# A change to a kernel

A Trainium2 kernel in raw Bass. Each change is traced through the code before it is run; then its result is given, and at the end why.

## The inputs

From the reference program:

~~~python
D_MODEL = 1024
BATCH = 1
SEQ = 256
DEPTH = 2
N_MIXERS = 2
HEAD_DIM = 64
N_Q_HEADS = D_MODEL // HEAD_DIM
N_KV_HEADS = N_Q_HEADS // 4
GQA_GROUP = N_Q_HEADS // N_KV_HEADS
WINDOW = 128
BLOCK = 128
REL_BUCKETS = 32
REL_MAX_DIST = 128
QKV_DIM = (N_Q_HEADS + 2 * N_KV_HEADS) * HEAD_DIM
CHUNK = 128
D_FFN_SG = 6 * D_MODEL
D_GATE = D_FFN_SG // 2
N_SG_GROUPS = 8
SG_GROUP_DIM = D_GATE // N_SG_GROUPS
N_KEYS = 128
N_EXPERTS = N_KEYS * N_KEYS
PEER_HEADS = 8
PEER_TOPK = 16
D_KEY = 256
D_HALF = D_KEY // 2
TOKEN_CHUNK = 128
NORM_EPS = 1e-6
LN_EPS = 1e-5
N_ATTN_LAYERS = (DEPTH + N_MIXERS - 1) // N_MIXERS
N_SG_LAYERS = DEPTH // N_MIXERS
kernel_name = "hybrid_swa_gmlp_peer_encoder"
_drawn_inputs = setup_inputs
def setup_inputs(seed: int = 0) -> dict:
    key = jax.random.key(seed)
    ks = jax.random.split(key, 20)
    nrm = jax.random.normal
    f32 = jnp.float32
    return {
        "x": nrm(ks[0], (BATCH, SEQ, D_MODEL), f32),
        "rel_table": 0.5 * nrm(ks[1], (REL_BUCKETS, N_Q_HEADS), f32),
        "mix_norm_g": 1.0 + 0.05 * nrm(ks[2], (DEPTH, D_MODEL), f32),
        "attn_w_in": nrm(ks[3], (N_ATTN_LAYERS, D_MODEL, QKV_DIM), f32) * D_MODEL ** -0.5,
        "attn_w_out": nrm(ks[4], (N_ATTN_LAYERS, N_Q_HEADS * HEAD_DIM, D_MODEL), f32) * (N_Q_HEADS * HEAD_DIM) ** -0.5,
        "attn_sink": 0.5 * nrm(ks[5], (N_ATTN_LAYERS, N_Q_HEADS), f32),
        "sg_w_in": nrm(ks[6], (N_SG_LAYERS, D_MODEL, D_FFN_SG), f32) * D_MODEL ** -0.5,
        "sg_ln_g": 1.0 + 0.05 * nrm(ks[7], (N_SG_LAYERS, D_GATE), f32),
        "sg_ln_b": 0.02 * nrm(ks[8], (N_SG_LAYERS, D_GATE), f32),
        "sg_w_spatial": nrm(ks[9], (N_SG_LAYERS, N_SG_GROUPS, CHUNK, CHUNK), f32) * CHUNK ** -0.5,
        "sg_b_spatial": 1.0 + 0.02 * nrm(ks[10], (N_SG_LAYERS, N_SG_GROUPS, CHUNK), f32),
        "sg_w_out": nrm(ks[11], (N_SG_LAYERS, D_GATE, D_MODEL), f32) * D_GATE ** -0.5,
        "ffn_norm_g": 1.0 + 0.05 * nrm(ks[12], (DEPTH, D_MODEL), f32),
        "peer_w_query": nrm(ks[13], (DEPTH, D_MODEL, PEER_HEADS * D_KEY), f32) * D_MODEL ** -0.5,
        "peer_sub_keys": nrm(ks[14], (DEPTH, PEER_HEADS, 2, N_KEYS, D_HALF), f32) * D_HALF ** -0.5,
        "peer_down": nrm(ks[15], (DEPTH, N_EXPERTS, D_MODEL), f32) * D_MODEL ** -0.5,
        "peer_up": nrm(ks[16], (DEPTH, N_EXPERTS, D_MODEL), f32) * PEER_HEADS ** -0.5,
        "final_norm_g": 1.0 + 0.05 * nrm(ks[17], (D_MODEL,), f32),
    }
def setup_inputs(seed=0):
    import zlib
    import numpy as np
    out = dict(_drawn_inputs(seed))
    spreads = {}
    factors = {}
    for name, (base, spread) in spreads.items():
        noise = np.random.default_rng([zlib.crc32(name.encode()), seed]).standard_normal(out[name].shape)
        drawn = base * np.exp(spread * noise) if base else spread * noise
        out[name] = __import__('jax').numpy.asarray(drawn.astype(out[name].dtype))
    for name, factor in factors.items():
        out[name] = (out[name] * factor).astype(out[name].dtype)
    return out
~~~

## The kernel

This version passes the check below. Parts that the changes do not touch are left out, as marked.

~~~python
from contextlib import ExitStack
import numpy as np
import concourse.bass as bass
from concourse import mybir
F32 = mybir.dt.float32
F32R = mybir.dt.float32r
BF16 = mybir.dt.bfloat16
U16 = mybir.dt.uint16
U32 = mybir.dt.uint32
ALU = mybir.AluOpType
ACT = mybir.ActivationFunctionType
AX = mybir.AxisListType
P = 128
D = 1024
T = 256
TT = T // P
KD = D // P
DEPTH = 2
HEADS, DH = 16, 64
PAIRS = HEADS // 2
# ... lines 21 to 23 left out
FT = FF // P
PH, TOPK, NK = 8, 16, 128
ITEMS = TT * PH
WIDE, NARROW = 4, 4
CAND = WIDE * TOPK + (TOPK - WIDE) * NARROW
HALF = NK // 2
SLOT = 7
# ... lines 31 to 37 stand in the diff
LOWEST = -3.0e38
GROUP = 4
RAW = 4
SPLIT = 4
AHEAD = 2
# ... lines 43 to 64 left out
def build(nc, x, attn_units, sg_units, query_units, down_units, up_units, sub_keys, rel_table, bucket_map, sink,
# ... lines 66 to 69 left out
    with ExitStack() as ctx:
        def sb(name, shape, dt=F32):
            return ctx.enter_context(nc.sbuf_tensor(name, shape, dt))
        def sem(name):
            return ctx.enter_context(nc.semaphore(name))
        x_hi = sb("x_hi", [P, KD, T], F32R)
        x_lo = sb("x_lo", [P, KD, T], F32R)
        raw = [sb(f"raw{s}", [P, D]) for s in range(RAW)]
        w_hi = [sb(f"w_hi{s}", [P, D], F32R) for s in range(SPLIT)]
        w_lo = [sb(f"w_lo{s}", [P, D], F32R) for s in range(SPLIT)]
        l_hi = [sb(f"l_hi{s}", [P, T], F32R) for s in range(GROUP)]
        l_lo = [sb(f"l_lo{s}", [P, T], F32R) for s in range(GROUP)]
        ident = sb("ident", [P, P])
# ... lines 83 to 90 left out
        gains = sb("gains", [P, 2 * DEPTH, KD])
        stat = sb("stat", [P, 8, 2])
# ... lines 93 to 97 left out
        HI = HALF * T
# ... lines 99 to 102 left out
        scaled = part(HI + 8192, TT * D).rearrange("p (t d) -> p t d", t=TT)
# ... lines 104 to 153 left out
            return product, same
        gain_row = part(HI + 10240, D)
        psum = ctx.enter_context(nc.psum_tensor("psum", [P, 8, 512], F32))
        y = [psum[:, 2 * t:2 * t + 2, :] for t in range(TT)]
# ... lines 158 to 163 stand in the diff
        used = sem("used")
        p1_read = sem("p1_read")
        l_hi_done = sem("l_hi_done")
        l_lo_done = sem("l_lo_done")
        x_landed = sem("x_landed")
        y_done = sem("y_done")
        h_done = sem("h_done")
# ... lines 171 to 175 left out
        gain_landed = sem("gain_landed")
        made = sem("made")
        ms_done = sem("ms_done")
        rstd_done = sem("rstd_done")
        scaled_done = sem("scaled_done")
        turned = sem("turned")
        xh_done = sem("xh_done")
        xl_done = sem("xl_done")
# ... lines 184 to 212 left out
        added = [[sem(f"added{n}_{t}") for t in range(TT)] for n in range(DEPTH)]
# ... lines 214 to 219 left out
        out_done = sem("out_done")
        out_stored = sem("out_stored")
        unit0, p10 = [], []
        at, pt = 0, 0
        for layer in range(DEPTH):
# ... lines 225 to 227 left out
            at = e["up"] + NK
# ... lines 229 to 233 left out
        l0 = [dict(mix=0, up=PAIRS), dict(mix=PAIRS + NK, up=PAIRS + NK + FT)]
        block = ctx.enter_context(nc.Block())
        @block.sync
        def _(sp):
            def load(n, source, i=0):
                if not (isinstance(i, int) and n < RAW):
                    sp.wait_ge(lo_done, i * GROUP + (n - RAW + 1))
                sp.dma_start(raw[n % RAW][:, :], source).then_inc(landed[n % RAW], 16)
            def stream(first, count, source):
# ... lines 243 to 248 left out
                with sp.Fori(start, passes) as i:
                    for c in range(GROUP):
                        load(first + c, source(i, c), i)
            def rows(a):
                return lambda i, c: a[bass.ds(i * GROUP + c, 1)].rearrange("o p n -> (o p) n")
            for t in range(TT):
                sp.dma_start(h[:, t, :], x[t * P:(t + 1) * P, :]).then_inc(x_landed, 16)
            sp.dma_start(table[0:BUCKETS, :], rel_table).then_inc(table_landed, 16)
            sp.dma_start(bucket_sb[0:BUCKETS + 1, :], bucket_map).then_inc(table_landed, 16)
            for layer in range(DEPTH):
                u = unit0[layer]
                stream(u["mix"], MIX_UNITS[layer], rows((attn_units, sg_units)[layer]))
                stream(u["query"], QUERY_UNITS, rows(query_units[layer]))
                stream(u["down"], NK, rows(down_units[layer]))
                def up_weights(c, i):
                    load(u["up"] + c, up_units[layer][:, bass.ds((i * GROUP + c) * D, D)], i)
                def up_gates(c, i):
                    sp.wait_ge(gated_up, i * GROUP + (layer * NK + c - G_TILES + 1))
                    sp.dma_start(g_t[c][:, :], gates[layer][bass.ds(i * GROUP + c, 1), :, :].rearrange("o p t -> (o p) t")
# ... lines 268 to 270 left out
                sp.wait_ge(added[layer][0], 16 * PH * TOPK)
                for c in range(GROUP):
                    sp.dma_start(g_t[c][:, 0:P], gates[layer][c, :, 0:P]).then_inc(g_landed[c], 16)
                sp.wait_ge(added[layer][1], 16 * PH * TOPK)
                for c in range(GROUP):
                    sp.dma_start(g_t[c][:, P:T], gates[layer][c, :, P:T]).then_inc(g_second[c], 16)
                with sp.Fori(1, NK // GROUP) as i:
# ... lines 278 to 287 stand in the diff
            pool.wait_ge(made, 1)
            pool.memset(neg_half[:, :], -0.5).then_inc(made, 1)
            pool.wait_ge(made, 2)
            pool.memset(table[BUCKETS:BUCKETS + 1, :], 1.0).then_inc(made, 1)
            pool.wait_ge(made, 3)
            pool.affine_select(out=ident[:, :], in_=ident[:, :], compare_op=ALU.not_equal, fill=1.0,
# ... lines 294 to 299 left out
            pool.dma_start(gains[:, :, :], mix_g).then_inc(const_landed, 16)
            pool.dma_start(sink_in, sink.partition_broadcast(P)).then_inc(const_landed, 16)
            n = [0]
            def root(t):
                n[0] += 1
                if n[0] > 1:
                    pool.wait_ge(rstd_done, n[0] - 1)
                pool.wait_ge(ms_done, n[0])
                pool.tensor_tensor(stat[:, 1, t], stat[:, 0, t], neg_half[:, t], ALU.pow).then_inc(rstd_done, 1)
            def roots():
                for t in range(TT):
                    root(slice(t, t + 1))
            def load_keys(layer):
                pool.dma_start(keys_t.rearrange("p n k -> p (n k)"), sub_keys[layer]).then_inc(keys_landed, 16)
            def clear(layer, chunks, at):
                for q in chunks:
                    pool.wait_ge(used, at(q))
# ... lines 317 to 338 left out
            pool.wait_ge(used, 8)
            load_keys(0)
            pool.wait_ge(made, 7)
            for layer in range(DEPTH):
                if layer == 0:
                    clear(0, range(NK // ZERO_UNITS), lambda q: 7 + 13 * q // 32)
                else:
                    roots()
                    at = unit0[1]["mix"]
# ... lines 348 to 351 left out
                pool.wait_ge(h_done, 4 * (2 * layer + 1))
                pool.dma_start(h_kept, h.rearrange("p t d -> p (t d)")).then_inc(h_stored, 16)
                scatter(layer)
                up = unit0[layer]["up"]
                if layer == 0:
                    at = up + HALF
                    for q in range(4):
                        c = slice(q * FF // 4, (q + 1) * FF // 4)
                        for where, what in ((g_bc[:, c], ln_g[c].partition_broadcast(P)),
# ... lines 361 to 363 left out
                            pool.wait_ge(used, at)
                            pool.dma_start(where, what).then_inc(sg_landed, 16)
                            at += 3
                    for q in range(4):
                        c = slice(q * FF // 4, (q + 1) * FF // 4)
                        pool.wait_ge(used, at)
                        pool.dma_start(bsp.rearrange("p j q -> p (j q)")[:, c], b_spatial[c].partition_broadcast(P)
                                       ).then_inc(sg_landed, 16)
                        at += 3
                    pool.wait_ge(used, up + KEYS_COLUMN + 16 * NK // T)
                    load_keys(1)
                for t in range(TT):
                    pool.wait_ge(used, up + H_COLUMN + (t + 1) * (D // T))
                    pool.dma_start(h[:, t, :], h_kept[:, t * D:(t + 1) * D]).then_inc(h_landed, 16)
                if layer:
                    pool.dma_start(gain_row, final_g.partition_broadcast(P)).then_inc(gain_landed, 16)
            roots()
        @block.scalar
        def _(act):
            def split_hi(n, i=0, group=GROUP):
                turns = group // RAW
                act.wait_ge(landed[n % RAW], i * (16 * turns) + 16 * (n // RAW + 1))
# ... lines 386 to 411 stand in the diff
            act.copy(bias_row_sb[0:HEADS, :], psum[0:HEADS, 0, :]).then_inc(bias_row_done, 1)
# ... lines 413 to 420 stand in the diff
                        split_hi(j + AHEAD)
                        act.wait_ge(used, j + 1)
                        act.copy(k_t[:, j, :], p1[0]).then_inc(p1_read, 1)
                    split_hi(2 + AHEAD)
                    split_hi(3 + AHEAD)
                    act.wait_ge(used, 4)
                    for t in range(TT):
                        act.copy(v_at[:, t, :], pg[t][:, 0:256]).then_inc(v_read, 1)
                    split_hi(4 + AHEAD)
                    def take_queries(j, unit, i=0):
                        act.wait_ge(used, i * GROUP + (unit + 1))
                        if j or not isinstance(i, int):
                            act.wait_ge(sc_done, i * 2 + j)
                        act.copy(q_back, p1[0].rearrange("p (b q) -> p b q", b=2)).then_inc(p1_read, 1)
# ... lines 435 to 440 left out
                    def take_turned(j, b, i=0):
                        act.wait_ge(pt_done, i * 4 + (2 * j + b + 1))
                        if not (j == 0 and isinstance(i, int)):
                            act.wait_ge(pv_done, i * 2 + j)
                        act.copy(prob_t[b][:, :, ::-1], psum[:, 5, :].rearrange("p (n q) -> p n q", n=4)
                                 ).then_inc(pt_read, 1)
                    take_queries(0, 4)
                    split_hi(5 + AHEAD)
# ... lines 449 to 451 left out
                    def pair(j, i=0):
# ... lines 453 to 466 left out
                        if uw:
                            act.wait_ge(used, i * GROUP + (uw + 1))
# ... lines 469 to 477 left out
                else:
                    with act.Fori(0, 3) as i:
                        for c in range(2):
                            for n in range(4):
                                split_hi(u["mix"] + 4 * c + n + AHEAD, i, 8)
                            act.wait_ge(used, i * 8 + (u["mix"] + 4 * c + 4))
                            for t in range(TT):
                                act.activation(v_sg[:, t, bass.ds(i * 1024 + 512 * c, 512)],
                                               psum[:, 2 * c + t, :], ACT.Gelu_apprx_tanh).then_inc(zv_read, 1)
                    m = u["mix"] + SG_V_UNITS
                    def tile(j, i=0):
                        first = j == 0 and isinstance(i, int)
                        un = m if first else m + 2 * j - 1
                        split_hi(un + AHEAD, i)
                        act.wait_ge(used, i * GROUP + (un + 1))
                        if not (first or (j == 1 and isinstance(i, int))):
                            act.wait_ge(gated_done, i * 2 + (j - 1))
                        act.activation(u_t[j % 2], p1[j % 2], ACT.Gelu_apprx_tanh).then_inc(p1_read, 1)
                        act.wait_ge(gated_done, i * 2 + (j + 1))
                        if not (first or (j == 1 and isinstance(i, int))):
                            act.wait_ge(used, i * GROUP + (m + 2 * j - 1))
                        act.copy(l_hi[j % 2][:, :], gated[j % 2]).then_inc(l_hi_done, 1)
                        if not first:
                            split_hi(m + 2 * j + AHEAD, i)
                    tile(0)
                    tile(1)
                    tile(2)
                    with act.Fori(0, (FT - 4) // 2) as i:
                        tile(3, i)
# ... lines 507 to 513 stand in the diff
                    act.activation(vals[:, item % 2, :], top1[:, item % 2, :], ACT.Exp, bias=least[:, item % 2:item % 2 + 1],
                                   accum_out=sums[:, item % 2:item % 2 + 1]).then_inc(exp_done, 1)
                def names(item):
                    t, head = item % TT, item // TT
                    act.wait_ge(found, ITEMS * layer + item + 1)
                    act.activation(ids2[:, :, :], chosen.rearrange("p (k o) -> p k o", o=1).broadcast_to([P, TOPK, 2]),
                                   ACT.Copy, scale=1.0 / T)
                    act.activation(ids[:, t, head, :], chosen, ACT.Copy, scale=1.0 / T)
                    act.activation(address[:, TOPK * item:TOPK * item + TOPK], chosen, ACT.Identity, bias=token[:, 0:1]
                                   ).then_inc(named, 1)
                for c in range(QUERY_UNITS):
                    split_hi(u["query"] + c + AHEAD)
                    act.wait_ge(used, u["query"] + c + 1)
                    act.copy(q_p[c % 2], p1[c % 2]).then_inc(p1_read, 1)
# ... lines 528 to 538 left out
                def evict(n, i=0, group=GROUP):
                    act.wait_ge(used, i * group + (u["down"] + n + 1))
                    act.activation(acts[:, bass.ds(i * group + n, 1), :], p1[n % 2].rearrange("p (o t) -> p o t", o=1),
# ... lines 542 to 552 left out
                def operand_hi(n, i=0):
                    act.wait_ge(gated_up, i * GROUP + (NK * layer + n + 1))
                    act.wait_ge(used, i * GROUP + (u["up"] + n - 3))
                    act.copy(l_hi[n % GROUP][:, :].rearrange("p (o t) -> p o t", o=1),
                             acts[:, bass.ds(i * GROUP + n, 1), :]).then_inc(l_hi_done, 1)
                for n in range(searched, NK):
# ... lines 559 to 561 left out
                    split_hi(u["down"] + n + AHEAD)
# ... lines 563 to 568 left out
                split_hi(u["up"] + 2)
                first_operand_hi(2)
                split_hi(u["up"] + 3)
# ... lines 572 to 575 left out
                split_hi(u["up"] + 4)
                operand_hi(4)
                split_hi(u["up"] + 5)
                with act.Fori(1, NK // GROUP - 1) as i:
# ... lines 580 to 591 stand in the diff
            def step(ins):
                own.inc(ins)
                dve.wait_ge(d, own.value())
            def split_lo(n, i=0, group=GROUP):
# ... lines 596 to 639 stand in the diff
                    step(dve.tensor_scalar(neg_sink, sink_in, -1.0, None, ALU.mult))
                norm_parts(2 * layer)
                if layer == 0:
                    for n in range(5):
                        split_lo(n + AHEAD)
                    dve.wait_ge(bias_landed, 16)
                    def scores_of(j, i=0):
                        own_pair = neg_sink[:, bass.ds(i * 4 + 2 * j, 2)]
                        dve.wait_ge(sc_done, i * 2 + (j + 1))
                        for b in range(2):
                            pr = prob[j % 2][b]
                            if not (j < 2 and isinstance(i, int)):
                                dve.wait_ge(pt_done, i * 4 + (2 * j - 3 + b))
                            step(dve.scalar_tensor_tensor(
                                out=pr, in0=psum[:, 6:8, T * b:T * b + T], scalar=DH ** -0.5,
                                in1=bias[:, bass.ds(i * 4 + 2 * j, 2), P * (1 - b):P * (1 - b) + T],
                                op0=ALU.mult, op1=ALU.add))
                            step(dve.tensor_reduce(sm[:, b, 0, :], pr, AX.X, ALU.max))
                            step(dve.scalar_tensor_tensor(out=sm[:, b, 1, :], in0=sm[:, b, 0, :], scalar=-1.0, in1=own_pair,
                                                          op0=ALU.mult, op1=ALU.min))
                            dve.tensor_tensor(sm[:, b, 3, :], sm[:, b, 1, :], own_pair, ALU.subtract).then_inc(nm_done, 1)
# ... lines 661 to 669 left out
                    def pair(j, i=0):
# ... lines 671 to 680 left out
                        dve.tensor_tensor(l_lo[0][:, :], pv, l_hi[0][:, :].bitcast(F32), ALU.subtract
                                          ).then_inc(l_lo_done, 1)
# ... lines 683 to 695 left out
                else:
# ... lines 697 to 707 left out
                    dve.tensor_scalar(stat[:, 0, :], stat[:, 3:5, 1], LN_EPS, None, ALU.add).then_inc(ms_done, 1)
                    dve.wait_ge(rstd_done, 7)
# ... lines 710 to 730 left out
                    def tile(j, i=0, last=False):
                        first = j == 0 and isinstance(i, int)
                        s = j % 2
                        un = m if first else m + 2 * j - 1
                        split_lo(un + AHEAD, i)
                        dve.wait_ge(mixed, i * 2 + (j + 1))
                        if not (j < 2 and isinstance(i, int)):
                            dve.wait_ge(l_hi_done, i * 2 + (l0[1]["mix"] + j - 1))
                        step(dve.tensor_tensor(gated[s].rearrange("p (c q) -> p c q", c=TT),
                                               pg[s][:, 0:T].rearrange("p (c q) -> p c q", c=TT),
                                               bsp[:, bass.ds(i * 2 + j, 1), :].broadcast_to([P, TT, P]), ALU.add))
                        dve.wait_ge(p1_read, i * 2 + (p["mix"] + j + 1))
                        dve.tensor_tensor(gated[s], gated[s], u_t[s], ALU.mult).then_inc(gated_done, 1)
                        if not last:
                            centred = centre_v(j + 1, i)
                        dve.wait_ge(l_hi_done, i * 2 + (l0[1]["mix"] + j + 1))
                        dve.tensor_tensor(l_lo[s][:, :], gated[s], l_hi[s][:, :].bitcast(F32), ALU.subtract
                                          ).then_inc(l_lo_done, 1)
                        if not last:
                            scale_v(j + 1, centred, i)
                        if not first:
                            split_lo(m + 2 * j + AHEAD, i)
# ... lines 753 to 756 left out
                    with dve.Fori(0, (FT - 4) // 2) as i:
                        own.loop(i, 6)
                        tile(3, i)
                        tile(4, i)
# ... lines 761 to 768 stand in the diff
                    return own.value()
                def after(m):
                    dve.wait_ge(d, m)
                    dve.sem_inc(passed, 1)
# ... lines 773 to 798 left out
                def candidates(item, m):
                    first, second = top2[:, item % 2, 0, :], top2[:, item % 2, 1, :]
# ... lines 801 to 1005 left out
                def gate(n, i=0):
                    dve.wait_ge(g_landed[n % G_TILES], i * 16 + 16 * (layer * NK // G_TILES + n // G_TILES + 1))
                    a = acts[:, bass.ds(i * GROUP + n, 1), :]
                    dve.tensor_tensor(a, a, g_t[n % G_TILES][:, :].rearrange("p (o t) -> p o t", o=1), ALU.mult
                                      ).then_inc(gated_up, 1)
                def operand_lo(n, i=0):
                    dve.wait_ge(l_hi_done, i * GROUP + (l0[layer]["up"] + n + 1))
                    dve.tensor_tensor(l_lo[n % GROUP][:, :].rearrange("p (o t) -> p o t", o=1), acts[:, bass.ds(i * GROUP + n, 1), :],
                                      l_hi[n % GROUP][:, :].bitcast(F32).rearrange("p (o t) -> p o t", o=1), ALU.subtract).then_inc(l_lo_done, 1)
                def first_gate(n):
                    dve.wait_ge(g_landed[n], 16 * (layer * NK // G_TILES + 1))
                    dve.tensor_tensor(acts[:, n, 0:P], acts[:, n, 0:P], g_t[n][:, 0:P], ALU.mult).then_inc(gated_first, 1)
# ... lines 1018 to 1021 left out
                def second_gate(n):
                    dve.wait_ge(g_second[n], 16 * (layer + 1))
                    dve.tensor_tensor(acts[:, n, P:T], acts[:, n, P:T], g_t[n][:, P:T], ALU.mult).then_inc(gated_up, 1)
                def second_operand_lo(n):
                    dve.wait_ge(l_hi_done, l0[layer]["up"] + n + 1)
                    dve.tensor_tensor(l_lo[n][:, P:T], acts[:, n, P:T], l_hi[n][:, P:T].bitcast(F32), ALU.subtract
                                      ).then_inc(l_lo_done, 1)
# ... lines 1029 to 1033 left out
                split_lo(u["up"] + 2)
                first_operand_lo(2)
                split_lo(u["up"] + 3)
# ... lines 1037 to 1042 left out
                gate(4)
                split_lo(u["up"] + 4)
                gate(5)
                operand_lo(4)
                split_lo(u["up"] + 5)
                with dve.Fori(1, NK // GROUP - 1) as i:
                    for c in range(GROUP):
# ... lines 1050 to 1069 stand in the diff
                pe.matmul(out_ap, hi_s, hi_m, start=start, stop=False)
                pe.matmul(out_ap, hi_s, lo_m, start=False, stop=False)
                return pe.matmul(out_ap, lo_s, hi_m, start=False, stop=stop)
            def transposed(n, bank, read, i=0, group=GROUP, norm=None):
                s = n % SPLIT
                pe.wait_ge(lo_done, i * group + (n + 1))
                if read is not None:
# ... lines 1077 to 1083 stand in the diff
            def tile_rows(n, s_l, t, first, last):
                s = n % SPLIT
                tok = slice(t * P, t * P + P)
                for b in range(2):
                    col = slice(512 * b, 512 * b + 512)
                    ins = three(psum[:, 2 * t + b, :], l_hi[s_l][:, tok], l_lo[s_l][:, tok], w_hi[s][:, col], w_lo[s][:, col],
                                first, last)
                    if last and 2 * t + b < 3:
                        ins.then_inc(y_done, 1)
                return ins
            def rows(n, s_l, operands, first, last, i=0, group=GROUP):
                pe.wait_ge(lo_done, i * group + (n + 1))
# ... lines 1096 to 1112 stand in the diff
                      ).then_inc(bias_row_pe, 1)
            for layer in range(DEPTH):
                u, p = unit0[layer], p10[layer]
                norm_turn(2 * layer)
                if layer == 0:
                    transposed(0, 0, None, norm=0)
                    transposed(1, 0, 1)
                    for n in (2, 3):
                        pe.wait_ge(lo_done, n + 1)
                        for kk in range(4):
                            k = 4 * (n - 2) + kk
                            c = slice(256 * kk, 256 * kk + 256)
                            for t in range(TT):
                                tok = slice(t * P, t * P + P)
                                ins = three(pg[t][:, 0:256], x_hi[:, k, tok], x_lo[:, k, tok], w_hi[n][:, c], w_lo[n][:, c],
                                            k == 0, k == KD - 1)
                        ins.then_inc(used, 1)
                    transposed(4, 0, 2)
                    pe.wait_ge(v_read, TT)
                    def scores_of(j, i=0):
                        pe.wait_ge(p1_read, i * 2 + (j + 3))
                        if not (j == 0 and isinstance(i, int)):
                            pe.wait_ge(nm_done, i * 4 + 2 * j)
                        for b in range(2):
                            for hd in range(2):
                                rows64 = slice(DH * hd, DH * hd + DH)
# ... lines 1139 to 1151 left out
                    def pair(j, i=0):
# ... lines 1153 to 1156 left out
                        if uq:
                            if not (j == 0 and isinstance(i, int)):
                                pe.wait_ge(l_lo_done, i * 2 + j)
                            transposed(uq, 0, i * 2 + (j + 4), i)
                        turn(j, 1, i)
                        if uw:
                            rows(uw, 0, i * 2 + j, j == 1, False, i)
                        if uq:
                            pe.wait_ge(p1_read, i * 2 + (j + 5))
                        elif j:
                            pe.wait_ge(l_lo_done, j)
# ... lines 1168 to 1184 left out
                    rows(19, 0, PAIRS, False, True)
                else:
                    def v_columns(i):
                        for c in range(2):
# ... lines 1189 to 1195 stand in the diff
                                    for t in range(TT):
                                        tok = slice(t * P, t * P + P)
                                        ins = three(psum[:, 2 * c + t, :], x_hi[:, k, tok], x_lo[:, k, tok],
                                                    w_hi[s][:, col], w_lo[s][:, col], k == 0, k == KD - 1)
                                ins.then_inc(used, 1)
                            if c == 0 and not isinstance(i, int):
                                pe.wait_ge(zv_read, i * 4)
                            if c == 1:
                                pe.wait_ge(zv_read, i * 4 + 2)
                    v_columns(0)
# ... lines 1206 to 1215 stand in the diff
                        for t in range(TT):
# ... lines 1217 to 1226 stand in the diff
                        tile(3, i)
                        tile(4, i)
                    tile(FT - 1)
                    rows(m + 2 * FT - 1, (FT - 1) % 2, l0[1]["mix"] + FT, False, True)
                norm_turn(2 * layer + 1)
                def against_keys(c, i):
                    pe.wait_ge(p1_read, i * GROUP + (p["query"] + c + 1))
                    if not (isinstance(i, int) and layer == 0 and c < 2):
# ... lines 1235 to 1239 left out
                def queries(i):
                    for c in range(GROUP):
                        transposed(u["query"] + c, c % 2, i * GROUP + (p["query"] + c - 1), i,
                                   norm=2 * layer + 1 if isinstance(i, int) and c == 0 else None)
                        if isinstance(i, int) and c == 1:
# ... lines 1245 to 1256 left out
                o0 = l0[layer]["up"]
                for c in range(GROUP):
                    pe.wait_ge(lo_done, u["up"] + c + 1)
                    pe.wait_ge(l_lo_first, GROUP * layer + c + 1)
                    tile_rows(u["up"] + c, c, 0, c == 0, False)
                for c in range(GROUP):
                    pe.wait_ge(l_lo_done, o0 + c + 1)
                    tile_rows(u["up"] + c, c, 1, c == 0, False).then_inc(used, 1)
                with pe.Fori(1, NK // GROUP - 1) as i:
# ... lines 1266 to 1272 stand in the diff
    n = np.abs(rel)
    nf = np.maximum(n, 1).astype(np.float32)
    ratio = np.log(nf / np.float32(exact)).astype(np.float32) / np.float32(np.log(MAX_DIST / exact))
    large = np.minimum(exact + (ratio * np.float32(half - exact)).astype(np.int32), half - 1)
# ... lines 1277 to 1282 left out
def columns(w):
    return w.reshape(KD, P, -1, P).transpose(2, 1, 0, 3).reshape(-1, P, D)
def kernel(x, rel_table, mix_norm_g, attn_w_in, attn_w_out, attn_sink, sg_w_in, sg_ln_g, sg_ln_b, sg_w_spatial,
# ... lines 1286 to 1288 left out
    order = [8 * (j % 2) + 4 * s + j // 2 for j in range(PAIRS) for s in range(2)]
    w_in, w_out = np.asarray(attn_w_in)[0], np.asarray(attn_w_out)[0]
    wq = columns(w_in[:, :HEADS * DH].reshape(D, HEADS, DH)[:, order].reshape(D, D))
    wk = columns(w_in[:, D:D + 256])
    wv = w_in[:, D + 256:].reshape(2, 4, P, 256).transpose(0, 2, 1, 3).reshape(2, P, D)
    wo = w_out.reshape(HEADS, DH, D)[order].reshape(PAIRS, P, D)
# ... lines 1295 to 1307 left out
    gains = np.stack([mix_g, ffn_g], 1).reshape(2 * DEPTH, KD, P).transpose(2, 0, 1)
    w_sp = np.asarray(sg_w_spatial)[0].transpose(2, 0, 1)
    arrays = dict(
# ... lines 1311 to 1317 left out
        gains=gains,
# ... lines 1319 to 1324 left out
    for layer in range(DEPTH):
# ... lines 1326 to 1341 left out
~~~

## The check

Each version is built for the chip and then run in the instruction-level simulator with its race detector on. The run must end, and the outputs must be finite and agree with the reference within bounds. A version can fail by a data race, a semaphore race, a deadlock, NaN or inf, wrong values, a read of memory that it has not written, or a refusal by the build. The simulator fills memory that was never written with NaN and refuses most reads of bytes that still belong to an earlier tile.

## Change 1, to the kernel above

~~~diff
--- before.py
+++ after.py
@@ -31,7 +31,7 @@
 SLOTS_FROM = 2
 FIRST_ITEMS = 3
 ZERO_UNITS = 4
-FILL = 26
+FILL = 16
 G_TILES = 4
 RMS_EPS, LN_EPS = 1e-6, 1e-5
 MASKED = -1.0e30
@@ -158,6 +158,8 @@
         p1 = [psum[:, 4 + s, 0:T] for s in range(2)]
         pv = psum[:, 4, T:2 * T]
         pg = [psum[:, 6 + s, :] for s in range(2)]
+        def turn_at(t, k):
+            return psum[:, 4 + 2 * t + k // 4, P * (k % 4):P * (k % 4) + P]
         landed = [sem(f"landed{s}") for s in range(RAW)]
         hi_done = sem("hi_done")
         lo_done = sem("lo_done")
@@ -278,10 +280,11 @@
                     for c in range(GROUP):
                         up_weights(c, i)
                         up_gates(c, i)
-            for t in range(TT):
-                sp.wait_ge(out_done, t + 1)
-                sp.dma_start(out[t * P:(t + 1) * P, :], scaled[:, t, :]).then_inc(out_stored, 16)
-            sp.wait_ge(out_stored, 16 * TT)
+            for q in range(2 * TT):
+                t, cols = q // 2, slice(D // 2 * (q % 2), D // 2 * (q % 2) + D // 2)
+                sp.wait_ge(out_done, q + 1)
+                sp.dma_start(out[t * P:(t + 1) * P, cols], scaled[:, t, cols]).then_inc(out_stored, 16)
+            sp.wait_ge(out_stored, 16 * 2 * TT)
         @block.gpsimd
         def _(pool):
             pool.memset(ident[:, :], 0.0).then_inc(made, 1)
@@ -386,26 +389,28 @@
                 if not (isinstance(i, int) and n < SPLIT):
                     act.wait_ge(used, i * group + (n - SPLIT + 1))
                 act.copy(w_hi[n % SPLIT][:, :], raw[n % RAW][:, :]).then_inc(hi_done, 1)
-            def squares(z):
+            def squares_first(z):
                 if z == 0:
                     act.wait_ge(x_landed, 16 * TT)
                 else:
                     act.wait_ge(h_done, 4 * (z - 1) + 2)
                 act.activation(scaled[:, 0, :], h[:, 0, :], ACT.Square, scale=D ** -0.5, accum_out=stat[:, 2, 0:1]
                                ).then_inc(sq_done, 1)
+            def squares_second(z):
                 if z:
                     act.wait_ge(h_done, 4 * (z - 1) + 3)
                 act.activation(scaled[:, 1, 0:D // 2], h[:, 1, 0:D // 2], ACT.Square, scale=D ** -0.5,
                                accum_out=stat[:, 2, 1:2]).then_inc(sq_done, 1)
             def norm_parts(z):
-                for b in range(KD // 2):
-                    act.wait_ge(turned, 4 * z + b + 1)
-                    for k in (2 * b, 2 * b + 1):
-                        ins = act.activation(x_hi[:, k, :], psum[:, 4 + b, T * (k % 2):T * (k % 2) + T], ACT.Copy,
-                                             scale=gains[:, z, k:k + 1])
-                    ins.then_inc(xh_done, 1)
+                for t in range(TT):
+                    for k in range(KD):
+                        if k % 4 == 0:
+                            act.wait_ge(turned, 4 * z + 2 * t + k // 4 + 1)
+                        act.activation(x_hi[:, k, t * P:t * P + P], turn_at(t, k), ACT.Copy,
+                                       scale=gains[:, z, k:k + 1]).then_inc(xh_done, 1)
             act.preload_act_table(ACT.Exp)
-            squares(0)
+            squares_first(0)
+            squares_second(0)
             for n in range(AHEAD):
                 split_hi(n)
             act.wait_ge(bias_row_pe, 1)
@@ -413,8 +418,6 @@
             act.wait_ge(const_landed, 32)
             for layer in range(DEPTH):
                 u, p = unit0[layer], p10[layer]
-                if layer:
-                    squares(2 * layer)
                 norm_parts(2 * layer)
                 if layer == 0:
                     for j in range(2):
@@ -507,7 +510,8 @@
                         tile(4, i)
                     tile(FT - 1)
                     split_hi(m + 2 * FT - 1 + AHEAD)
-                squares(2 * layer + 1)
+                squares_first(2 * layer + 1)
+                squares_second(2 * layer + 1)
                 norm_parts(2 * layer + 1)
                 def exponentials(item):
                     act.wait_ge(shifted, ITEMS * layer + item + 1)
@@ -580,12 +584,17 @@
                     for c in range(GROUP):
                         split_hi(u["up"] + c + AHEAD, i)
                         operand_hi(c + 1, i)
-                for n in range(NK - GROUP, NK):
-                    if layer < DEPTH - 1 or n < NK - AHEAD:
-                        split_hi(u["up"] + n + AHEAD)
-                    if n < NK - 1:
-                        operand_hi(n + 1)
-            squares(2 * DEPTH)
+                split_hi(u["up"] + NK - 2)
+                operand_hi(NK - 3)
+                split_hi(u["up"] + NK - 1)
+                operand_hi(NK - 2)
+                operand_hi(NK - 1)
+                if layer < DEPTH - 1:
+                    split_hi(u["up"] + NK)
+                squares_first(2 * layer + 2)
+                if layer < DEPTH - 1:
+                    split_hi(u["up"] + NK + 1)
+                squares_second(2 * layer + 2)
         @block.vector
         def _(dve):
             own = Count(d)
@@ -596,44 +605,58 @@
                 dve.wait_ge(hi_done, i * group + (n + 1))
                 dve.tensor_tensor(w_lo[n % SPLIT][:, :], raw[n % RAW][:, :], w_hi[n % SPLIT][:, :].bitcast(F32),
                                   ALU.subtract).then_inc(lo_done, 1)
-            def norm(z, scale):
-                order = 2 * z + (1 if z > 2 else 0)
+            def halves(t):
+                return [(t, slice(D // 2 * b, D // 2 * b + D // 2)) for b in range(2)]
+            def norm_first(z):
                 dve.wait_ge(sq_done, 2 * z + 1)
                 dve.tensor_scalar(stat[:, 0, 0:1], stat[:, 2, 0:1], RMS_EPS, None, ALU.add).then_inc(ms_done, 1)
+            def norm_second(z):
                 step(dve.tensor_tensor_reduce(scaled[:, 1, D // 2:], h[:, 1, D // 2:], h[:, 1, D // 2:], 1.0 / D, 0.0,
                                               ALU.mult, ALU.add, stat[:, 6, 1:2]))
                 dve.wait_ge(sq_done, 2 * z + 2)
                 dve.scalar_tensor_tensor(out=stat[:, 0, 1:2], in0=stat[:, 2, 1:2], scalar=RMS_EPS, in1=stat[:, 6, 1:2],
                                          op0=ALU.add, op1=ALU.add).then_inc(ms_done, 1)
+            def rooted(z, t):
+                dve.wait_ge(rstd_done, 2 * z + (1 if z > 2 else 0) + t + 1)
+            def norm(z):
+                norm_first(z)
+                norm_second(z)
                 for t in range(TT):
-                    dve.wait_ge(rstd_done, order + t + 1)
-                    scale(t)
+                    rooted(z, t)
+                    to_scaled(t)
             def to_scaled(t):
-                dve.tensor_scalar(scaled[:, t, :], h[:, t, :], stat[:, 1, t:t + 1], None, ALU.mult
-                                  ).then_inc(scaled_done, 1)
+                for t, cols in halves(t):
+                    dve.tensor_scalar(scaled[:, t, cols], h[:, t, cols], stat[:, 1, t:t + 1], None, ALU.mult
+                                      ).then_inc(scaled_done, 1)
+            def to_out(t):
+                for t, cols in halves(t):
+                    dve.scalar_tensor_tensor(out=scaled[:, t, cols], in0=h[:, t, cols], scalar=stat[:, 1, t:t + 1],
+                                             in1=gain_row[:, cols], op0=ALU.mult, op1=ALU.mult).then_inc(out_done, 1)
             def norm_parts(z):
-                for b in range(KD // 2):
-                    dve.wait_ge(xh_done, 4 * z + b + 1)
-                    for k in (2 * b, 2 * b + 1):
-                        ins = dve.scalar_tensor_tensor(out=x_lo[:, k, :], in0=psum[:, 4 + b, T * (k % 2):T * (k % 2) + T],
-                                                       scalar=gains[:, z, k:k + 1], in1=x_hi[:, k, :].bitcast(F32),
+                for t in range(TT):
+                    for k in range(KD):
+                        tok = slice(t * P, t * P + P)
+                        dve.wait_ge(xh_done, TT * KD * z + KD * t + k + 1)
+                        ins = dve.scalar_tensor_tensor(out=x_lo[:, k, tok], in0=turn_at(t, k),
+                                                       scalar=gains[:, z, k:k + 1], in1=x_hi[:, k, tok].bitcast(F32),
                                                        op0=ALU.mult, op1=ALU.subtract)
-                    ins.then_inc(xl_done, 1)
-            def residual(n, last_unit):
-                for q in range(4):
-                    t, cols = q // 2, slice(D // 2 * (q % 2), D // 2 * (q % 2) + D // 2)
+                        if t == TT - 1:
+                            ins.then_inc(xl_done, 1)
+            def residual(n, t, last_unit):
+                for b, (t, cols) in enumerate(halves(t)):
+                    q = 2 * t + b
                     if q < 3:
                         dve.wait_ge(y_done, 3 * n + q + 1)
                     else:
                         dve.wait_ge(used, last_unit)
                     dve.tensor_tensor(h[:, t, cols], psum[:, q, :], h[:, t, cols], ALU.add).then_inc(h_done, 1)
-                dve.wait_ge(h_done, 4 * n + 4)
+                dve.wait_ge(h_done, 4 * n + 2 * t + 2)
             dve.wait_ge(x_landed, 16 * TT)
             dve.wait_ge(made, 7)
             for layer in range(DEPTH):
                 u, p = unit0[layer], p10[layer]
-                norm(2 * layer, to_scaled)
                 if layer == 0:
+                    norm(0)
                     for n in range(AHEAD):
                         split_lo(n)
                     dve.wait_ge(const_landed, 32)
@@ -761,8 +784,9 @@
                         own.end((FT - 4) // 2)
                     tile(FT - 1, 0, True)
                     split_lo(m + 2 * FT - 1 + AHEAD)
-                residual(2 * layer, u["query"])
-                norm(2 * layer + 1, to_scaled)
+                for t in range(TT):
+                    residual(2 * layer, t, u["query"])
+                norm(2 * layer + 1)
                 norm_parts(2 * layer + 1)
                 def mark(ins):
                     own.inc(ins)
@@ -1050,20 +1074,33 @@
                         gate(c + 2, i)
                         operand_lo(c + 1, i)
                         split_lo(u["up"] + c + AHEAD, i)
-                for n in range(NK - GROUP, NK):
-                    if n < NK - 2:
-                        gate(n + 2)
-                    if n < NK - 1:
-                        operand_lo(n + 1)
-                    if layer < DEPTH - 1 or n < NK - AHEAD:
-                        split_lo(u["up"] + n + AHEAD)
+                gate(NK - 2)
+                operand_lo(NK - 3)
+                split_lo(u["up"] + NK - 2)
+                gate(NK - 1)
+                operand_lo(NK - 2)
+                split_lo(u["up"] + NK - 1)
+                operand_lo(NK - 1)
                 dve.wait_ge(h_landed, 16 * TT * (layer + 1))
-                residual(2 * layer + 1, u["up"] + NK)
-            dve.wait_ge(gain_landed, 16)
-            def to_out(t):
-                dve.scalar_tensor_tensor(out=scaled[:, t, :], in0=h[:, t, :], scalar=stat[:, 1, t:t + 1], in1=gain_row,
-                                         op0=ALU.mult, op1=ALU.mult).then_inc(out_done, 1)
-            norm(2 * DEPTH, to_out)
+                z = 2 * layer + 2
+                residual(z - 1, 0, u["up"] + NK)
+                if layer < DEPTH - 1:
+                    split_lo(u["up"] + NK)
+                norm_first(z)
+                rooted(z, 0)
+                if layer < DEPTH - 1:
+                    to_scaled(0)
+                    split_lo(u["up"] + NK + 1)
+                else:
+                    dve.wait_ge(gain_landed, 16)
+                    to_out(0)
+                residual(z - 1, 1, u["up"] + NK)
+                norm_second(z)
+                rooted(z, 1)
+                if layer < DEPTH - 1:
+                    to_scaled(1)
+                else:
+                    to_out(1)
         @block.tensor
         def _(pe):
             def three(out_ap, hi_s, lo_s, hi_m, lo_m, start, stop):
@@ -1077,7 +1114,7 @@
                     pe.wait_ge(p1_read, read)
                 for k in range(KD):
                     if norm is not None:
-                        pe.wait_ge(xl_done, 4 * norm + k // 2 + 1)
+                        pe.wait_ge(xl_done, KD * norm + k + 1)
                     w = slice(k * P, k * P + P)
                     ins = three(p1[bank], w_hi[s][:, w], w_lo[s][:, w], x_hi[:, k, :], x_lo[:, k, :], k == 0, k == KD - 1)
                 ins.then_inc(used, 1)
@@ -1096,17 +1133,21 @@
                 pe.wait_ge(l_lo_done, operands)
                 tile_rows(n, s_l, 0, first, last)
                 tile_rows(n, s_l, 1, first, last).then_inc(used, 1)
+            def fill():
+                for k in range(FILL):
+                    pe.transpose(psum[:, 7, P * (k % 4):P * (k % 4) + P], x_lo[:, k % KD, P:T].bitcast(F32), ident[:, :])
             def norm_turn(z):
-                if z:
-                    for k in range(FILL):
-                        pe.transpose(psum[:, 7, P * (k % 4):P * (k % 4) + P], x_lo[:, k % KD, 0:P].bitcast(F32), ident[:, :])
+                if z % 2:
+                    fill()
                 for t in range(TT):
-                    pe.wait_ge(scaled_done, TT * z + t + 1)
                     for k in range(KD):
-                        at = T * (k % 2) + P * t
-                        ins = pe.transpose(psum[:, 4 + k // 2, at:at + P], scaled[:, t, k * P:(k + 1) * P], ident[:, :])
-                        if t == TT - 1 and k % 2:
+                        if k % 4 == 0:
+                            pe.wait_ge(scaled_done, 4 * z + 2 * t + k // 4 + 1)
+                        ins = pe.transpose(turn_at(t, k), scaled[:, t, k * P:(k + 1) * P], ident[:, :])
+                        if k % 4 == 3:
                             ins.then_inc(turned, 1)
+                    if z == 2 and t == 0:
+                        fill()
             pe.wait_ge(made, 4)
             pe.wait_ge(table_landed, 32)
             pe.matmul(psum[0:HEADS, 0, :], table[0:BUCKETS + 1, :], bucket_sb[0:BUCKETS + 1, :], start=True, stop=True
@@ -1189,7 +1230,7 @@
                             for n in range(4):
                                 s = (u["mix"] + 4 * c + n) % SPLIT
                                 pe.wait_ge(lo_done, i * 8 + (u["mix"] + 4 * c + n + 1))
-                                pe.wait_ge(xl_done, 4 * 2 + n + 1)
+                                pe.wait_ge(xl_done, KD * 2 + 2 * n + 2)
                                 for kk in range(2):
                                     k = 2 * n + kk
                                     col = slice(512 * kk, 512 * kk + 512)
@@ -1206,10 +1247,7 @@
                     with pe.Fori(1, SG_V_UNITS // 8) as i:
                         v_columns(i)
                     m = u["mix"] + SG_V_UNITS
-                    def tile(j, i=0):
-                        first = j == 0 and isinstance(i, int)
-                        un = m if first else m + 2 * j - 1
-                        transposed(un, j % 2, (p["mix"] + j - 1) + i * 2, i)
+                    def mix(j, i=0):
                         pe.wait_ge(vn_done, i * 2 + (j + 1))
                         if not (j < 2 and isinstance(i, int)):
                             pe.wait_ge(gated_done, i * 2 + (j - 1))
@@ -1217,10 +1255,14 @@
                             ins = pe.matmul(pg[j % 2][:, t * P:t * P + P], v_norm[j % 2][:, t, :],
                                             wsp[:, bass.ds(i * 2 + j, 1), :].rearrange("p o q -> p (o q)"), start=True, stop=True)
                         ins.then_inc(mixed, 1)
-                        if not first:
-                            rows(m + 2 * j, (j - 1) % 2, i * 2 + (l0[1]["mix"] + j), j == 1, False, i)
+                    def tile(j, i=0):
+                        transposed(m + 2 * j - 1, j % 2, (p["mix"] + j - 1) + i * 2, i)
+                        if j == 1 and isinstance(i, int):
+                            mix(0)
+                        mix(j, i)
+                        rows(m + 2 * j, (j - 1) % 2, i * 2 + (l0[1]["mix"] + j), j == 1, False, i)
                     pe.wait_ge(sg_landed, 16 * SG_LOADS)
-                    tile(0)
+                    transposed(m, 0, p["mix"] - 1)
                     tile(1)
                     tile(2)
                     with pe.Fori(0, (FT - 4) // 2) as i:
@@ -1266,7 +1308,11 @@
                     for c in range(GROUP):
                         rows(u["up"] + c, c, i * GROUP + (o0 + c + 1), False, False, i)
                 for c in range(NK - GROUP, NK):
-                    rows(u["up"] + c, c % GROUP, o0 + c + 1, False, c == NK - 1)
+                    pe.wait_ge(lo_done, u["up"] + c + 1)
+                    pe.wait_ge(l_lo_done, o0 + c + 1)
+                    tile_rows(u["up"] + c, c % GROUP, 0, False, c == NK - 1)
+                for c in range(NK - GROUP, NK):
+                    tile_rows(u["up"] + c, c % GROUP, 1, False, c == NK - 1).then_inc(used, 1)
 def buckets():
     half, exact = BUCKETS // 2, BUCKETS // 4
     rel = np.arange(4 * P) - (2 * P - 1)
~~~

### Trace

1. Hunks in order.
- `FILL` 26 to 16.
- `turn_at(t, k)`: bank `4 + 2t + k//4`, columns `128*(k%4)`.
- SP: four half-row stores, `out_done` 1..4, `out_stored` 64.
- ACT: `squares` split in two; `norm_parts` runs per (t, k), waits `turned`, gives 16 `xh_done` per norm.
- ACT: squares moved to the layer tail; tail of the up loop reordered.
- DVE: `norm` split; `scaled_done` and `out_done` per half; `norm_parts` waits `xh_done` per (t, k), 8 `xl_done` per norm; `residual` per t; tail interleaved.
- PE: `xl_done` thresholds; `fill` reads `x_lo[:, k, P:T]` into bank 7; `norm_turn` writes `turn_at`; `mix` split from `tile`; the last four up units run tile 0, then tile 1.

2. Counts. `scaled_done` gains 4 per norm and PE waits `4z+2t+k//4+1`, 1..4 at z=0; half k//4 covers columns `k*P`. `turned` gains 4 per norm, one per bank, matching ACT's wait. `xh_done` gains 16, DVE waits `16z+8t+k+1`. `xl_done` gains 8, at t=1 only; PE waits `8*norm+k+1`, and `16+2n+2` covers k=2n and 2n+1. `out_done` reaches 4, `out_stored` 64. All agree.

3. Banks in `norm_parts`. Before the change ACT did both copies of bank `4+b` and put `xh_done` on the last one: `ins.then_inc(xh_done, 1)` after the loop `for k in (2 * b, 2 * b + 1)`. DVE entered bank `4+b` only after that, while ACT moved to bank `5+b`. Now, at z=0, t=0:
- ACT waits `turned >= 1`, reads `turn_at(0,0)` = bank 4 columns 0:128, `xh_done` becomes 1.
- DVE `dve.wait_ge(xh_done, TT * KD * z + KD * t + k + 1)` passes at 1 and reads `in0=turn_at(0,0)`, bank 4 columns 0:128, all 128 partitions.
- ACT's next instruction, k=1, has no wait (`if k % 4 == 0` only) and reads bank 4 columns 128:256, all 128 partitions.
- The same holds for k=1 and 2 on DVE against k=2 and 3 on ACT, then for banks 5, 6 and 7 (t=1, k=4..6 in bank 7).

Does anything keep DVE's read of bank 4 apart from ACT's? ACT's `norm_parts` waits on `turned` alone, which PE raises; DVE raises nothing at t=0, and `xl_done` is awaited only by PE. The Trainium skill, "PSUM — Partial Sum Buffer", states that any two engines on one bank and quadrant at once raise the collision error, a ScalarE read with a VectorE read included, and also at disjoint columns. The two reads are unordered in the first norm on every schedule. This is a PSUM bank conflict.

4. PE against readers in `norm_turn`. `turned` sits on k=3 and k=7, the last transpose of each bank; the same page says matmuls complete in program order. PE then moves to another bank. At z=2, t=0 `fill()` writes bank 7 while ACT and DVE read banks 4 and 5; t=1 overwrites all four column blocks of bank 7 afterwards, in PE order. No clash here.

5. `fill` reading `x_lo[:, k, P:T]` at z=2. DVE writes those bytes at t=1 after `xh_done >= 32+8+k+1`, behind `turned >= 11`, which PE raises after the fill. DVE's t=0 writes touch columns 0:128 only, so the move to `P:T` avoids them. The bytes were written in norm 1 and PE awaited `xl_done` up to 16. For odd z the fill precedes every `turned` of that norm. Closed by `act.wait_ge(turned, ...)`.

6. First writers after the norm. `transposed(0, 0, None, norm=0)` writes `p1[0]` in bank 4 after `xl_done >= 1`, raised by DVE at t=1, k=0; DVE's queue is FIFO and its bank 4 reads (t=0, k=0..3) come earlier, ACT's through `xh_done >= 9`. For z=3 the bank is 4 again (`c % 2` = 0). Writes to `pg` in banks 6 and 7 follow `xl_done >= 8`. `v_columns` writes banks 0..3; bank 2 and 3 readers are `residual(1, 1)`, which precedes `to_scaled(1)` and so `xl_done >= 18`. Closed.

7. Early ACT writes of `x_hi[:, k, 0:128]` at z=2. PE's last reads of `x_hi` are the down units, long before `turned >= 9` in PE order. The up matmuls read `l_hi`, `l_lo` and `w`. Closed by `turned`.

8. PE tail, with up = U. Tile 0 of units 124..127 runs without raising `used`, which stands at U+124. ACT's needs: `split_hi(U+126)` waits `used >= U+123`, `split_hi(U+127)` U+124, `operand_hi(127)` waits `U+127-3` = U+124. All can be met before the tail. `y_done` rises twice at tile 0 of unit 127 and once at tile 1 (2t+b = 0, 1, 2), three as before. Slots 0..3 of `w` and `l` are all distinct for the four units.

9. Is there a cycle at the tail of layer 0? ACT `split_hi(U+128)` waits `used >= U+125`, raised by tile 1 of unit 124, which needs nothing further. DVE `residual(1, 0)` waits `y_done` 4 and 5, raises `h_done` to 6, then `split_lo(U+128)` waits ACT's split. ACT `squares_first(2)` waits `h_done >= 6`. DVE `norm_first(2)` waits `sq_done >= 5`; `rooted(2, 0)` waits `rstd_done >= 5` from pool's `roots()` in layer 1, which follows only DMA issues gated by `used` at `H_COLUMN`, a constant that is left out; DVE already waits `h_landed` from those DMAs. `split_hi(U+129)` waits U+126. `squares_second(2)` waits `h_done >= 7`, raised in `residual(1, 1)` after `split_lo(U+129)`, whose `split_hi` precedes it on ACT. `residual` q=3 waits `used >= U+128`. No cycle appears.

10. DVE reading banks 0 and 1 in `residual(1, 0)` while PE writes banks 2 and 3 for tile 1: different banks. ACT's `squares_first` writes `scaled[:, 0, :]` earlier than before, a region carved with `part(HI + 8192, ...)`; `h_done >= 6` follows `y_done` from tile 0 of unit 127, which follows `l_lo_done` of the last operand, so reads of `acts` are over. The carving lines are left out. `to_scaled(0)` overwrites `scaled[:, 0]` after `sq_done` by way of `ms_done` and `rstd_done`. `to_scaled(1)` follows `sq_done >= 2z+2` and the `step` on the reduce.

11. Last norm, z=4: `rooted(4, t)` waits `8+1+t+1` = 10 and 11, the old values. The store of `scaled[:, 0, cols]` overlaps writes to `scaled[:, 1]` only.

12. `mix` reorder. PE now runs `transposed(m)`, `transposed(m+1)` into bank 5, `mix(0)`, `mix(1)`, `rows(m+2)`. `transposed(m+1)` needs `lo_done >= m+2`: ACT's `split_hi(un + AHEAD)` at tile 0 is unit m+2, so m+1 was split earlier, and the DVE lines for that are left out. Its `p1_read` wait is `p["mix"]`, a count reached before the gelu of tile 0. `used` keeps its order m, m+1, m+2. `mix(1)` waits `vn_done >= 2`, raised by `scale_v(1)` in DVE's tile 0, after `mixed >= 1` and `l_hi_done`; ACT's tile 0 waits `used >= m+1` and `gated_done >= 1`, both reachable. No stall follows from the printed lines.

13. Weighing. Counts agree, no cycle was found, and steps 4 to 12 close or rest on omitted lines. Step 3 stands: ACT and DVE read bank 4 with nothing ordering them, from the first norm onward, where the earlier code kept them one bank apart. It involves reads of disjoint columns only, and the Trainium skill does not say whether the simulator's detector flags such a pair; it does class it as a collision. The forecast is a data race by PSUM bank conflict in `norm_parts(0)`.

Verdict before the run: it fails with a data race (chance of passing: 14 in 100).

### Result

The version failed with a data race.

~~~text
PsumBankConflict: PSUM bank conflict (core 0): DVE READ(psum) and the earlier Activation READ(psum) both use PSUM bank 4, partitions 0-31, and nothing orders them: the earlier instruction is Activation instruction #9 and engine DVE is only synchronized with Activation instructions through #6.
Prior Instruction I-2418 : ACT Activation out=[dt.float32r@x_hi_set+768:[[2048, 128], [1, 128]]] in=[dt.float32@psum_set+2432:[[4096, 128], [1, 128]], 0, dt.float32@gains_set+3:[[32, 128], [1, 1]], 0] func=ActivationFunctionType.Copy  update:S[xh_done]++1
Current Instruction I-4876 : DVE TensorScalarPtr wait:S[xh_done]>=1 out=[dt.float32r@x_lo_set:[[2048, 128], [1, 128]]] in=[dt.float32@psum_set+2048:[[4096, 128], [1, 128]], dt.float32@gains_set:[[32, 128], [1, 1]], dt.float32@x_hi_set:[[2048, 128], [1, 128]]] op0=AluOpType.mult reverse0=False op1=AluOpType.subtract reverse1=False apply_transpose=False is_tensor_scalar_addr=False is_scalar_tensor_tensor=True is_tensor_tensor_scan=False negate_second_output=False 
~~~

## Trying a fix

Step 3 found this fault. DVE's `S[xh_done]>=1` read is `turn_at(0, 0)` at 2048; Activation #9 reads 2432, which is `turn_at(0, 3)`, also bank 4, while DVE is synchronized only through #6. DVE has to wait for ACT's fourth read of each bank.

~~~diff
--- before.py
+++ after.py
@@ -637,5 +637,5 @@
                     for k in range(KD):
                         tok = slice(t * P, t * P + P)
-                        dve.wait_ge(xh_done, TT * KD * z + KD * t + k + 1)
+                        dve.wait_ge(xh_done, TT * KD * z + KD * t + 4 * (k // 4) + 4)
                         ins = dve.scalar_tensor_tensor(out=x_lo[:, k, tok], in0=turn_at(t, k),
                                                        scalar=gains[:, z, k:k + 1], in1=x_hi[:, k, tok].bitcast(F32),
~~~

At z=0 DVE now waits for 4, 8, 12 and 16 on banks 4, 5, 6 and 7, so ACT has left each bank for good. ACT's `norm_parts` needs nothing from DVE's `norm_parts`, hence no cycle, and every increment stays as it was. PE still waits for `xl_done`. The remaining risk is a later fault in the reordered tail or in `mix`, where left-out lines matter; the traced orders there look sound. Chance of passing: 85 in 100.

The patched version passed the check.

The run confirms that a wait per bank is enough for the whole program under this check; the patched version was not run on a chip. The patch cures the fault, and gives up the overlap of the two engines within a bank. "has to wait for ACT's fourth read" is too strong: waits in ACT's `norm_parts` on DVE's reads could also order them. "for good" holds only within the norm: ACT later copies `p1[0]`, bank 4.

## Why change 1 failed

The rule comes from the Trainium skill, "PSUM — Partial Sum Buffer": two engines may not use one bank and quadrant at once, read against read and disjoint columns included. In the earlier kernel `ins.then_inc(xh_done, 1)` sat on ACT's last read of each bank, so DVE entered a bank after ACT had left it.

By that page a chip would raise `PSUM_COLLISION` (status 1004) with mostly wrong reads wherever the two overlap; not run.

The trace in hindsight. Step 3 decided it, with the right bank, engines, wait value and norm; it paired DVE's k=0 with ACT's k=1, while the message names k=3.

Step 9 is false in "follows only DMA issues gated by `used` at `H_COLUMN`": pool's `roots()` also follows waits on `used` from `up + HALF` and at `up + KEYS_COLUMN + 16 * NK // T`, on `h_done`, and `scatter(layer)`. These precede the `h` loads that DVE awaits, so its conclusion holds.

Step 11 is false in "overlaps writes to `scaled[:, 1]` only": after `out_done >= 1` SP stores the first half of `scaled[:, 0]` while DVE may still be writing its second half in `to_out(0)`. The columns are disjoint, so no fault follows.

Steps 7, 9, 10 and 12 rested on left-out lines (down units, `H_COLUMN`, the carving, `vn_done`). The failing run settles step 13's doubt: the detector flags read against read at disjoint columns. The trace named no second fault, and the patched version's run showed none.

To carry over. When a change makes a semaphore between two engines that use PSUM finer, or packs more blocks into a bank, check for each read or write whether every access of the other engine to the same bank and quadrant is ordered against it, even at disjoint columns.
